# A change to a kernel

A Trainium2 kernel in raw Bass for eight cores. Each change is traced through the code before it is run; then its result is given, and at the end why.

## The inputs

From the reference program:

~~~python
D_MODEL = 1024
BATCH = 8
SEQ = 2048
DEPTH = 2
DEC_BATCH = 128
DEC_SEQ = 4
PAST_LEN = 16384
PAGE_SIZE = 128
EXPAND = 2
D_MIX = EXPAND * D_MODEL
D_A = D_MIX // 2
D_B = D_MIX - D_A
N_HEADS_A = 8
HEAD_DIM_A = D_A // N_HEADS_A
N_HEADS_B = 8
CONV_A_W = 31
CONV_B_W = 3
D_IN = 3 * D_A + 4 * D_B
RMS_EPS = 1e-6
LN_EPS = 1e-5
kernel_name = "hybrid_conformer_shortconv_decode_step"
def setup_inputs(seed: int = 0) -> dict:
    key = jax.random.key(seed)
    ks = jax.random.split(key, 14)
    f32 = jnp.float32
    x_prompt = jax.random.normal(ks[0], (BATCH, SEQ, D_MODEL), f32)
    x_sample = jax.random.normal(ks[1], (DEC_BATCH, DEC_SEQ, D_MODEL), f32)
    state_conv_a = 0.5 * jax.random.normal(ks[2], (DEPTH, DEC_BATCH, CONV_A_W - 1, D_A), f32)
    state_conv_b = 0.5 * jax.random.normal(ks[3], (DEPTH, DEC_BATCH, CONV_B_W - 1, D_B), f32)
    norm_g = 1.0 + 0.02 * jax.random.normal(ks[4], (DEPTH, D_MODEL), f32)
    w_in = jax.random.normal(ks[5], (DEPTH, D_MODEL, D_IN), f32) * D_MODEL ** -0.5
    conv_a_w = jax.random.normal(ks[6], (DEPTH, CONV_A_W, D_A), f32) * CONV_A_W ** -0.5
    conv_a_b = 0.01 * jax.random.normal(ks[7], (DEPTH, D_A), f32)
    ln_a_g = 1.0 + 0.02 * jax.random.normal(ks[8], (DEPTH, D_A), f32)
    ln_a_b = 0.01 * jax.random.normal(ks[9], (DEPTH, D_A), f32)
    conv_b_w = jax.random.normal(ks[10], (DEPTH, CONV_B_W, D_B), f32) * CONV_B_W ** -0.5
    w_out = jax.random.normal(ks[11], (DEPTH, D_MIX, D_MODEL), f32) * D_MIX ** -0.5
    final_g = 1.0 + 0.02 * jax.random.normal(ks[12], (D_MODEL,), f32)
    return {"x_prompt": x_prompt, "x_sample": x_sample,
            "state_conv_a": state_conv_a, "state_conv_b": state_conv_b,
            "norm_g": norm_g, "w_in": w_in, "conv_a_w": conv_a_w, "conv_a_b": conv_a_b,
            "ln_a_g": ln_a_g, "ln_a_b": ln_a_b, "conv_b_w": conv_b_w, "w_out": w_out,
            "final_g": final_g}
~~~

## The kernel

This version passes the check below. Parts that the changes do not touch are left out, as marked.

~~~python
from contextlib import ExitStack
import numpy as np
import concourse.bass as bass
import concourse.mybir as mybir
from concourse.bass_utils import run_bass_kernel_spmd
F32 = mybir.dt.float32
BF16 = mybir.dt.bfloat16
AF = mybir.ActivationFunctionType
ALU = mybir.AluOpType
N_CORES = 8
D = 1024
DEPTH = 2
SEQ = 2048
NS = 16
DS = 4
NSD = NS * DS
T = SEQ + NSD
KC = 8
WA = 31
WB = 3
RMS_EPS = 1e-6
LN_EPS = 1e-5
BLOCKS = [(0, 424), (424, 424), (848, 424), (1272, 424), (1696, 416)]
NB = len(BLOCKS)
BW = 424
NPL = SEQ - BLOCKS[-1][0]
NW = 10
HP = 16
HQ = NPL // 2
QN = SEQ // 2
UQ = HP + QN
UHN = (WA - 1) * NS
USW = NS * (WA - 1 + DS)
NM = 4
NT = 8
RW = BW + 4 * (NM - 1)
NR = 2
NSQ = 4
VHN = (WB - 1) * NS
VSW = NS * (WB - 1 + DS)
A, B = "A", "B"
class Rot:
    def __init__(self, ids):
        self.ids = list(ids)
        self.i = 0
    def next(self):
        v = self.ids[self.i % len(self.ids)]
        self.i += 1
        return v
def weight_order():
    order, at = [], {}
# ... lines 52 to 66 left out
W_ORDER, W_AT = weight_order()
# ... lines 68 to 80 left out
W_USER = weight_user()
def plan():
    out = []
    th, tt, d2, ac, rr, banks = Rot(range(2)), Rot(range(2)), Rot(range(2)), Rot(range(2)), Rot(range(3)), Rot(range(8))
    w = {"loaded": 0, "dead": 0}
    def add(what, *key, at=None):
        out.append((what, key, at))
    def wload(n, gate=None):
        for _ in range(n):
            if w["loaded"] < len(W_ORDER) and w["loaded"] < w["dead"] + NW:
                add("wload", w["loaded"], at=gate)
                w["loaded"] += 1
    def wneed(i):
        wload(i - w["loaded"])
    def squares(n, b):
        for kp in range(4):
            add("sq", n, b, kp)
    def sums(n, b, bank):
        for kp in range(4):
            add("ss", n, b, kp, at=bank)
    def root(n, b):
        add("rr", n, b, at=rr.next())
    def stats(n, b, bank):
        squares(n, b)
        sums(n, b, bank)
        root(n, b)
    def apply(n, b, ks=range(KC)):
        for k in ks:
            add("ha", n, b, k)
    def final(b, ks, split=False):
        for k in ks:
            if split:
                add("fscale", b, k)
                add("fmul", b, k)
            else:
                add("fin", b, k)
            if k % 2:
                add("ystore", b, k // 2)
    def norm(n, b, ks):
        if n < DEPTH:
            apply(n, b, ks)
        else:
            final(b, ks)
    def conv(h, p, bk):
        for half in range(2):
            add("conv", h, p, half, at=bk[half])
        for half in range(2):
            add("cast", h, p, half, at=bk[half])
    bd = {}
    def mean(h, b, bank):
        add("mean", h, b, at=bank)
        add("d2", h, b, at=(bank, d2.next()))
        bd[h, b] = bank
    def var(h, b, bank):
        add("var", h, b, at=bank)
    def rstd(h, b, bank):
        add("rstd", h, b, at=(bank, 2 if b == NB - 1 else b % 2))
    tt_of = {}
    def norm_tt(h, b):
        tt_of[h, b] = tt.next()
        add("tt", h, b, at=(bd[h, b], tt_of[h, b]))
    def silu(h, b):
        add("silu", h, b, at=tt_of[h, b])
    def y(h, b):
        add("y", h, b, at=tt_of[h, b])
    th_of = {}
    def tanh(h, b, bank):
        th_of[h, b] = th.next()
        add("tanh", h, b, at=(bank, th_of[h, b]))
    def glu(h, b, bank):
        add("u", h, b, at=(bank, th_of[h, b]))
        add("copy", h, b)
# ... lines 153 to 217 left out
    def late_single(b, prev2):
        if b == 0 and prev2 is not None:
            norm_tt(prev2, 4)
            silu(prev2, 4)
    def out_block(o, b, next_bank, hook=None):
        for m in range(KC):
            bk = next_bank()
            add("out", o, b, m, at=bk)
            add("add", o, b, m, at=bk)
            if hook is not None:
                hook(m)
    def samples(h):
        j = h % 8
        w["dead"] += 3
        if j == 7:
            wload(1)
        add("samp", h, 0)
        wload(1 if j == 7 else 2)
        add("samp", h, 1)
        if j < 7:
            add("hista", h + 1)
# ... lines 239 to 242 left out
        def gate(b):
            add("gate", 0, b, at=bk[b][0])
        def value_z(b):
            add("val", 0, b, at=bk[b][1])
            add("z", 0, b, at=bk[b][2])
        def evac(b):
            tanh(0, b, bk[b][0])
            glu(0, b, bk[b][1])
            add("sz", 0, b, at=bk[b][2])
# ... lines 252 to 280 left out
        wload(1, gate=("u", 0, 3))
# ... lines 282 to 299 left out
    def a_step(h, b, cur, prev, prev2):
        l, j = divmod(h, 8)
        sg, sv, sz = step_banks[b]
        def extra(at):
            if h == 1 and b == 0:
                if at == 0:
                    norm_tt(0, 0)
                    norm_tt(0, 1)
                elif at == 1:
                    silu(0, 0)
                    silu(0, 1)
                elif at == 2:
                    y(0, 0)
                    y(0, 1)
            if h == 8:
                if b < 3 and at == 2:
                    apply(1, b + 2)
                if b == 0 and at == 1:
                    squares(1, 4)
                elif b == 0 and at == 3:
                    sums(1, 4, 6)
                    root(1, 4)
        pipe(0, b, cur, prev, prev2)
        extra(0)
        add("gate", h, b, at=sg)
        tanh(h, b, sg)
        pipe(1, b, cur, prev, prev2)
        late_single(b, prev2)
        extra(1)
        add("val", h, b, at=sv)
        glu(h, b, sv)
        pipe(2, b, cur, prev, prev2)
# ... lines 332 to 340 left out
    pend = []
    def taps(h, b, acc):
        add("taps", h, b, at=acc)
    def flush():
        while pend:
            h, b = pend.pop(0)
            acc = ac.next()
            taps(h, b, acc)
            add("yb", h, b, at=acc)
    def b_step(h, b, first, mid=None):
        l, j = divmod(h, 8)
        last = b == NB - 1
        prev = 8 * l + 7
        if first:
            bz, bg, bc, bh = ((2, 3, 0, 1), (0, 1, 2, 3), (0, 1, 2, 3), (2, 3, 0, 1), (0, 1, 2, 3))[b]
            pipe(0, b, None, prev, prev - 1)
        else:
            bz, bg = banks.next(), banks.next()
        add("bz", h, b, at=bz)
        if b == 2:
            add("bhist", h)
        if first:
            pipe(1, b, None, prev, prev - 1)
        add("szb", h, b, at=bz)
        if first:
            late_single(b, prev - 1)
        add("bg", h, b, at=bg)
        add("gbz", h, b, at=bg)
        if first:
            pipe(2, b, None, prev, prev - 1)
        if pend and pend[0][1] % 2:
            flush()
        if not first:
            bc = banks.next()
        slot = th.next()
        add("bc", h, b, at=bc)
        add("cg", h, b, at=(bc, slot))
        if mid is not None:
            mid()
        if not first:
            bh = banks.next()
        add("bh", h, b, at=bh)
        if first:
            pipe(3, b, None, prev, prev - 1)
        add("v", h, b, at=(bh, slot))
        if not first:
            flush()
        pend.append((h, b))
        if last and not first:
            flush()
    add("consts")
    wload(1)
    wload(2, gate=("x", 0, 3))
    add("um")
    wload(2)
    b0_rot = ((2, 3, 6, 7, 0, 1), (0, 1, 4, 5, 6, 7, 2, 3), (0, 1, 4, 5, 2, 3), (2, 3, 4, 5, 0, 1), (0, 1, 4, 5, 6, 7, 2, 3))
    out_rot = ((0, 2, 3, 1), (1, 0, 2, 1, 0, 2, 3, 2), (3, 1, 0, 2), (0, 3, 2, 1), (2, 3, 1, 2, 3, 1, 0, 3))
    for l in range(DEPTH):
        for j in range(8):
            h = 8 * l + j
# ... lines 401 to 421 left out
        for j in range(8):
            h = 8 * l + j
            o = {0: 1, 3: 2, 7: 3}.get(j)
            wneed(W_AT[B, l, j] + (8 if o else 4))
            if j == 6 and l + 1 < DEPTH:
                add("prep", 8)
            if l == 0 and j == 1:
                add("cw_a", 1)
            if l == 0 and j in (1, 4):
                add("oacopy", j // 4)
            n = l + 1
            end = n == DEPTH
            def out_norm(b):
                if j == 7 and b == 1:
                    stats(n, 0, banks.next())
                def hook(m):
                    if j != 7 or b == 0:
                        return
                    if b == 1 and m >= 4:
                        norm(n, 0, [2 * m - 8, 2 * m - 7])
                    elif b in (2, 3) and m == 1:
                        stats(n, b - 1, banks.next())
                        if end:
                            final(b - 1, range(4), True)
                    elif b == 4 and m == 0:
                        squares(n, 3)
                        if end:
                            final(2, range(4, KC), True)
                    elif b == 4 and m == 4:
                        sums(n, 3, banks.next())
                        root(n, 3)
                        if end:
                            final(3, range(4), True)
                out_block(4 * l + o, b, banks.next, hook)
                if j == 7 and b == 3 and end:
                    final(1, range(4, KC))
                elif j == 7 and b == 4:
                    norm(n, 3 if end else 1, range(4 if end else 0, KC))
            for b in range(NB):
                if j == 0:
                    b_step(h, b, True)
                    if b == NB - 1:
                        w["dead"] += 4
                    wload(4)
                    out_block(4 * l + o, b, Rot(b0_rot[b]).next)
                    if b == 1:
                        add("astore", l)
                    if b % 2:
                        hp, bp = pend.pop(0)
                        acc = ac.next()
                        taps(hp, bp, acc)
                        add("yb", hp, bp, at=acc)
                    elif b == NB - 1:
                        flush()
                else:
                    b_step(h, b, False, (lambda: out_norm(b - 2)) if o and b >= 2 else None)
                    if b == NB - 1:
                        w["dead"] += 4
                    wload(4)
            if j == 7:
                add("bstore", l)
            if o and j:
                out_norm(NB - 2)
                out_norm(NB - 1)
            if o:
                w["dead"] += 4
    stats(DEPTH, NB - 1, banks.next())
    final(NB - 1, range(KC))
    return out
PLAN = plan()
SIGNALS = {"taps": lambda h, b: 7 if b == NB - 1 else 3, "rr": lambda n, b: 2, "rstd": lambda h, b: 2,
           "samp": lambda h, half: 6,
           "u": lambda h, b: 4 if b == NB - 1 else 1, "v": lambda h, b: 4 if b == NB - 1 else 1}
def counts():
    table, total = {}, {}
    for what, key, _ in PLAN:
        total[what] = total.get(what, 0) + SIGNALS.get(what, lambda *k: 1)(*key)
        table[(what, *key)] = total[what]
    return table
COUNT = counts()
RR_SLOT = {key: at for what, key, at in PLAN if what == "rr"}
RR_BANK = {(key[0], key[1]): at for what, key, at in PLAN if what == "ss"}
D2_SLOT = {key: at[1] for what, key, at in PLAN if what == "d2"}
class Once:
    def __init__(self, engine):
        self.engine = engine
        self.seen = {}
    def wait_ge(self, sem, value):
        if self.seen.get(sem.num, 0) < value:
            self.engine.wait_ge(sem, value)
            self.seen[sem.num] = value
def build_nc():
    nc = bass.Bass("TRN2", target_bir_lowering=False)
    es = ExitStack()
    def din(name, shape, dt=F32):
        return nc.dram_tensor(name, list(shape), dt, kind="ExternalInput").ap()
    def dout(name, shape, dt=F32):
        return nc.dram_tensor(name, list(shape), dt, kind="ExternalOutput").ap()
# ... lines 520 to 536 left out
    def sb(name, shape, dt):
        return es.enter_context(nc.sbuf_tensor(name, list(shape), dt))
    x_sb = sb("x_sb", [128, KC, T], F32)
    h_sb = sb("h_sb", [128, KC, T], BF16)
# ... lines 541 to 548 left out
    sq = sb("sq", [128, NSQ, 2, BW], BF16)
# ... lines 550 to 553 left out
    rstd_t = sb("rstd_t", [128, 3, BW], F32)
    tt_t = sb("tt_t", [128, 2, BW], F32)
    acc = sb("acc", [128, 2, BW], F32)
# ... lines 557 to 566 left out
    vecs = sb("vecs_sb", [128, 72], F32)
# ... lines 568 to 570 left out
    psum = es.enter_context(nc.psum_tensor("ps", [128, 8, 512], F32))
    stage_sem = {what: es.enter_context(nc.semaphore("s_" + what)) for what in dict.fromkeys(s[0] for s in PLAN)}
    def dma_sem(name):
        return es.enter_context(nc.semaphore("d_" + name))
# ... lines 575 to 578 left out
    vecs_in, cmat_in, cwa_in, cwb_in, histb_in, um_in = [dma_sem(n) for n in ("vecs", "cmat", "cwa", "cwb", "histb", "um")]
    y_out = [dma_sem(f"y{q}") for q in range(4)]
    a_out, b_out, copy_out = dma_sem("a_out"), dma_sem("b_out"), dma_sem("copy_out")
    def done(what, *key, less=0):
        return stage_sem[what], COUNT[(what, *key)] - less
    def weight(i):
        return w_in[i % NW], 16 * (i // NW + 1)
    def copied(h, p):
        n = 3 * h + p
        return rep_in[n % NR], 128 * (n // NR + 1)
    def bank(i, n):
        return psum[:, i, 0:n]
    def sz_slot(h, b):
        return b if b < NB - 1 else NB - 1 + h % 2
    def cols(b):
        return BLOCKS[b]
    def bias_of(h):
        return cbias[:, h:h + 1]
    def finals(b):
        return [(f, b, k) for k in range(KC) for f in ("fin", "fmul") if (f, b, k) in COUNT]
    def tensor(e):
        pe = Once(e)
        emptied = {}
        def claim(bk):
            if bk in emptied:
                pe.wait_ge(*done(*emptied[bk]))
        def project(i, l, b, bk, what):
            c0, n = cols(b)
            slot = i % NW
            pe.wait_ge(*weight(i))
            claim(bk)
            for k in range(KC):
                pe.wait_ge(*done("ha", l, b, k))
                mm = e.matmul(bank(bk, n), lhsT=wsl[:, slot, k * 128:(k + 1) * 128], rhs=h_sb[:, k, c0:c0 + n],
                              start=(k == 0), stop=(k == KC - 1))
            mm.then_inc(stage_sem[what], 1)
        for what, key, at in PLAN:
            if what == "ss":
                n, b, kp = key
                nb = cols(b)[1]
                pe.wait_ge(*done("consts"))
                if kp == 0:
                    claim(at)
                pe.wait_ge(*done("sq", n, b, kp))
                for i in range(2):
                    mm = e.matmul(bank(at, nb), lhsT=ones_s[:], rhs=sq[:, kp, i, 0:nb],
# ... lines 625 to 627 left out
            elif what == "bias":
                claim(at)
                pe.wait_ge(cmat_in, 16)
                pe.wait_ge(vecs_in, 16)
                e.matmul(psum[:, at, 0:16], lhsT=cmat[:, 0:128], rhs=vecs[:, 16:32], start=True, stop=True).then_inc(stage_sem["bias"], 1)
                emptied[at] = ("cbias",)
            elif what in ("gate", "val", "z"):
# ... lines 635 to 657 left out
            elif what == "mean":
# ... lines 659 to 669 left out
                if single:
                    pe.wait_ge(*done("cmat16"))
                    pe.wait_ge(*done("samp", h, 1))
                    mm = e.matmul(psum[:, at, NPL:cols(b)[1]], lhsT=cmat16[:], rhs=cbs[:], start=False, stop=True, skip_group_check=True)
                mm.then_inc(stage_sem["mean"], 1)
                emptied[at] = ("tt", h, b)
            elif what == "var":
                h, b = key
                nb = cols(b)[1]
                claim(at)
                pe.wait_ge(*done("d2", h, b))
                e.matmul(bank(at, nb), lhsT=ones_v[:], rhs=d2[:, D2_SLOT[h, b], 0:nb], start=True, stop=True).then_inc(stage_sem["var"], 1)
                emptied[at] = ("rstd", h, b)
            elif what == "out":
# ... lines 684 to 688 left out
                for kk in range(4):
                    pe.wait_ge(*weight(i0 + kk))
                    pe.wait_ge(*done("y" if part < 2 else "yb", 8 * l + 4 * (part % 2) + kk, b))
                for kk in range(4):
                    mm = e.matmul(bank(at, n), lhsT=wsl[:, (i0 + kk) % NW, m * 128:(m + 1) * 128], rhs=y_sb[:, kk, c0:c0 + n],
                                  start=(kk == 0), stop=(kk == 3))
                mm.then_inc(stage_sem["out"], 1)
                emptied[at] = ("add", o, b, m)
    def scalar(e):
        act = Once(e)
        root_free, th_free, sz_free, d2_free = {}, {}, {}, {}
        for what, key, at in PLAN:
            if what == "consts":
                e.dma_start(out=vecs[:], in_=vecs_d).then_inc(vecs_in, 16)
                e.dma_start(out=cmat[:], in_=cmat_d).then_inc(cmat_in, 16)
            elif what == "cw_a":
                l, = key
                if l:
                    act.wait_ge(*done("prep", 8 * l - 1))
                e.dma_start(out=cw_a[:], in_=cw_a_d[:, l]).then_inc(cwa_in, 16)
            elif what == "cw_b":
# ... lines 710 to 715 left out
            elif what == "cbias":
                act.wait_ge(*done("bias"))
                e.activation(out=cbias[:], in_=psum[:, at, 0:16], func=AF.Copy).then_inc(stage_sem["cbias"], 1)
            elif what == "sq":
                n, b, kp = key
                c0, nb = cols(b)
                if n == 0:
                    act.wait_ge(x_in[b][kp], 16)
                else:
                    act.wait_ge(*done("add", 4 * n - 1, b, 2 * kp))
                    act.wait_ge(*done("add", 4 * n - 1, b, 2 * kp + 1))
                if b:
                    act.wait_ge(*done("ss", n, b - 1, kp))
                elif n:
                    act.wait_ge(*done("samp", 8 * n - 1, 1))
                e.activation(out=sq[:, kp, :, 0:nb], in_=x_sb[:, 2 * kp:2 * kp + 2, c0:c0 + nb], func=AF.Square).then_inc(stage_sem["sq"], 1)
            elif what == "rr":
                n, b = key
                nb = cols(b)[1]
                act.wait_ge(*done("ss", n, b, 3))
                for reader in root_free.get(at, ()):
                    act.wait_ge(*done(*reader))
                e.activation(out=rstd_t[:, at, 0:nb], in_=bank(RR_BANK[n, b], nb), func=AF.Ln, bias=RMS_EPS).then_inc(stage_sem["rr"], 1)
                act.wait_ge(*done("rr", n, b, less=1))
                e.activation(out=rstd_t[:, at, 0:nb], in_=rstd_t[:, at, 0:nb], func=AF.Exp, scale=-0.5).then_inc(stage_sem["rr"], 1)
                root_free[at] = [("ha", n, b, KC - 1)] if n < DEPTH else finals(b)
            elif what == "tanh":
                h, b = key
                bk, slot = at
                n = cols(b)[1]
                act.wait_ge(*done("gate", h, b))
                if slot in th_free:
                    act.wait_ge(*done(*th_free[slot]))
                e.activation(out=th_t[:, slot, 0:n], in_=bank(bk, n), func=AF.Tanh, scale=0.5).then_inc(stage_sem["tanh"], 1)
                th_free[slot] = ("u", h, b)
            elif what == "cg":
                h, b = key
                bk, slot = at
                n = cols(b)[1]
                act.wait_ge(*done("bc", h, b))
                act.wait_ge(*done(*th_free[slot]))
                e.activation(out=th_t[:, slot, 0:n], in_=bank(bk, n), func=AF.Copy).then_inc(stage_sem["cg"], 1)
                th_free[slot] = ("v", h, b)
            elif what in ("sz", "szb"):
                h, b = key
                n = cols(b)[1]
                slot = sz_slot(h, b)
                act.wait_ge(*done("z" if what == "sz" else "bz", h, b))
                if slot in sz_free:
                    act.wait_ge(*done(*sz_free[slot]))
                e.activation(out=sz_t[:, slot, 0:n], in_=bank(at, n), func=AF.Silu).then_inc(stage_sem[what], 1)
                sz_free[slot] = ("y" if what == "sz" else "yb", h, b)
            elif what == "d2":
                h, b = key
                bk, slot = at
                n = cols(b)[1]
                act.wait_ge(*done("mean", h, b))
                act.wait_ge(*done("cbias"))
                if slot in d2_free:
                    act.wait_ge(*done(*d2_free[slot]))
                e.activation(out=d2[:, slot, 0:n], in_=bank(bk, n), func=AF.Square, bias=bias_of(h)).then_inc(stage_sem["d2"], 1)
                d2_free[slot] = ("var", h, b)
            elif what == "rstd":
                h, b = key
                bk, slot = at
                n = cols(b)[1]
                act.wait_ge(*done("var", h, b))
                for reader in root_free.get(slot, ()):
                    act.wait_ge(*done(*reader))
                e.activation(out=rstd_t[:, slot, 0:n], in_=bank(bk, n), func=AF.Ln, bias=LN_EPS).then_inc(stage_sem["rstd"], 1)
                act.wait_ge(*done("rstd", h, b, less=1))
                e.activation(out=rstd_t[:, slot, 0:n], in_=rstd_t[:, slot, 0:n], func=AF.Exp, scale=-0.5).then_inc(stage_sem["rstd"], 1)
                root_free[slot] = [("tt", h, b)]
            elif what == "silu":
                h, b = key
                n = cols(b)[1]
                act.wait_ge(vecs_in, 16)
                act.wait_ge(*done("tt", h, b))
                e.activation(out=tt_t[:, at, 0:n], in_=tt_t[:, at, 0:n], func=AF.Silu,
                             scale=vecs[:, 32 + h:33 + h], bias=vecs[:, 48 + h:49 + h]).then_inc(stage_sem["silu"], 1)
            elif what == "fscale":
                b, k = key
                c0, n = cols(b)
                act.wait_ge(*done("sq", DEPTH, b, 3))
                e.activation(out=x_sb[:, k, c0:c0 + n], in_=x_sb[:, k, c0:c0 + n], func=AF.Copy,
                             scale=vecs[:, 64 + k:65 + k]).then_inc(stage_sem["fscale"], 1)
    def vector(e):
        dve = Once(e)
        tt_free, acc_free = {}, {}
        for what, key, at in PLAN:
# ... lines 806 to 812 left out
            elif what == "ha":
                n, b, k = key
                c0, nb = cols(b)
                dve.wait_ge(vecs_in, 16)
                dve.wait_ge(*done("rr", n, b))
                if n == 0:
                    dve.wait_ge(x_in[b][k // 2], 16)
# ... lines 820 to 822 left out
                e.scalar_tensor_tensor(out=h_sb[:, k, c0:c0 + nb], in0=x_sb[:, k, c0:c0 + nb], scalar=vecs[:, 8 * n + k:8 * n + k + 1],
                                       in1=rstd_t[:, slot, 0:nb], op0=ALU.mult, op1=ALU.mult).then_inc(stage_sem["ha"], 1)
            elif what == "fin":
                b, k = key
# ... lines 827 to 831 left out
                                       in1=rstd_t[:, slot, 0:n], op0=ALU.mult, op1=ALU.mult).then_inc(stage_sem["fin"], 1)
# ... lines 833 to 850 left out
            elif what == "u":
# ... lines 852 to 866 left out
                e.scalar_tensor_tensor(out=ubuf[:, :, q0:q0 + HQ], in0=th_t[:, slot, 0:NPL].rearrange("r (p q) -> r p q", p=2), scalar=1.0,
                                       in1=bank(bk, NPL).rearrange("r (p q) -> r p q", p=2),
                                       op0=ALU.add, op1=ALU.mult).then_inc(stage_sem["u"], 1)
                if h:
                    dve.wait_ge(*done("samp", h - 1, 1))
                e.scalar_tensor_tensor(out=usam[:, UHN:USW], in0=th_t[:, slot, NPL:n], scalar=1.0, in1=psum[:, bk, NPL:n],
                                       op0=ALU.add, op1=ALU.mult).then_inc(stage_sem["u"], 1)
                if l:
                    dve.wait_ge(b_out, 32 * l)
                e.scalar_tensor_tensor(out=oa_t[:, j, 0:hw], in0=th_t[:, slot, HQ - hw:HQ], scalar=1.0, in1=psum[:, bk, HQ - hw:HQ],
                                       op0=ALU.add, op1=ALU.mult).then_inc(stage_sem["u"], 1)
                e.scalar_tensor_tensor(out=oa_t[:, j, hw:], in0=th_t[:, slot, NPL - hw:n], scalar=1.0, in1=psum[:, bk, NPL - hw:n],
                                       op0=ALU.add, op1=ALU.mult).then_inc(stage_sem["u"], 1)
            elif what == "cast":
                h, p, half = key
# ... lines 882 to 887 left out
                e.tensor_copy(cb[:, half, 0:n], bank(at, n)).then_inc(stage_sem["cast"], 1)
            elif what == "tt":
                h, b = key
                bk, slot = at
                n = cols(b)[1]
                dve.wait_ge(*done("cbias"))
                dve.wait_ge(*done("rstd", h, b))
                if slot in tt_free:
                    dve.wait_ge(*done(*tt_free[slot]))
                rs = 2 if b == NB - 1 else b % 2
                e.scalar_tensor_tensor(out=tt_t[:, slot, 0:n], in0=bank(bk, n), scalar=bias_of(h), in1=rstd_t[:, rs, 0:n],
                                       op0=ALU.add, op1=ALU.mult).then_inc(stage_sem["tt"], 1)
                tt_free[slot] = ("y", h, b)
            elif what == "y":
                h, b = key
                l, j = divmod(h, 8)
                c0, n = cols(b)
                dve.wait_ge(*done("silu", h, b))
                dve.wait_ge(*done("sz", h, b))
                o = 4 * l + j // 4
                if o:
                    dve.wait_ge(*done("out", o - 1, b, KC - 1))
                e.tensor_tensor(out=y_sb[:, j % 4, c0:c0 + n], in0=tt_t[:, at, 0:n], in1=sz_t[:, sz_slot(h, b), 0:n],
                                op=ALU.mult).then_inc(stage_sem["y"], 1)
            elif what == "add":
                o, b, m = key
                c0, n = cols(b)
                dve.wait_ge(*done("out", o, b, m))
                e.tensor_tensor(out=x_sb[:, m, c0:c0 + n], in0=x_sb[:, m, c0:c0 + n], in1=bank(at, n), op=ALU.add).then_inc(stage_sem["add"], 1)
            elif what == "astore":
                l, = key
# ... lines 919 to 933 left out
            elif what == "v":
# ... lines 935 to 944 left out
                if b < NB - 1:
                    e.tensor_tensor(out=ubuf[:, b % 2, q0:q0 + n], in0=bank(bk, n), in1=th_t[:, slot, 0:n], op=ALU.mult).then_inc(stage_sem["v"], 1)
                    continue
                e.tensor_tensor(out=ubuf[:, :, q0:q0 + HQ], in0=bank(bk, NPL).rearrange("r (p q) -> r p q", p=2),
                                in1=th_t[:, slot, 0:NPL].rearrange("r (p q) -> r p q", p=2), op=ALU.mult).then_inc(stage_sem["v"], 1)
                e.tensor_tensor(out=vsam[:, VHN:], in0=psum[:, bk, NPL:n], in1=th_t[:, slot, NPL:n], op=ALU.mult).then_inc(stage_sem["v"], 1)
                dve.wait_ge(a_out, 32 * (l + 1))
                e.tensor_tensor(out=ob_t[:, j, 0:1], in0=psum[:, bk, HQ - 1:HQ], in1=th_t[:, slot, HQ - 1:HQ], op=ALU.mult).then_inc(stage_sem["v"], 1)
                e.tensor_tensor(out=ob_t[:, j, 1:], in0=psum[:, bk, NPL - 1:n], in1=th_t[:, slot, NPL - 1:n], op=ALU.mult).then_inc(stage_sem["v"], 1)
            elif what == "taps":
                h, b = key
# ... lines 956 to 959 left out
                def tap(out, v, k, step):
                    wcol = cw_b[:, l, j, k:k + 1]
                    if k == 0:
                        ins = e.tensor_scalar_mul(out=out, in0=v, scalar1=wcol)
                    else:
                        dve.wait_ge(*done("taps", h, b, less=SIGNALS["taps"](h, b) - step))
                        ins = e.scalar_tensor_tensor(out=out, in0=v, scalar=wcol, in1=out, op0=ALU.mult, op1=ALU.add)
                    ins.then_inc(stage_sem["taps"], 1)
                dve.wait_ge(cwb_in, 16)
                if at in acc_free:
                    dve.wait_ge(*done(*acc_free[at]))
                acc_free[at] = ("yb", h, b)
                dve.wait_ge(*done("v", h, b, less=3 if b == NB - 1 else 0))
                if b == NB - 1:
                    a3 = ac[:, 0:NPL].rearrange("r (p q) -> r p q", p=2)
                    tap(a3, ubuf[:, :, q0 - 1:q0 - 1 + HQ], 0, 0)
                    tap(a3, ubuf[:, :, q0:q0 + HQ], 2, 1)
                    tap(ac[:, 0:HQ], ubuf[:, 1, q0 - 1:q0 - 1 + HQ], 1, 2)
                    tap(ac[:, HQ:NPL], ubuf[:, 0, q0:q0 + HQ], 1, 3)
# ... lines 979 to 990 left out
            elif what == "yb":
# ... lines 992 to 995 left out
                dve.wait_ge(*done("gbz", h, b))
                dve.wait_ge(*done("out", 4 * l + 1 + j // 4, b, KC - 1))
                e.tensor_tensor(out=y_sb[:, j % 4, c0:c0 + n], in0=acc[:, at, 0:n], in1=sz_t[:, sz_slot(h, b), 0:n],
                                op=ALU.mult).then_inc(stage_sem["yb"], 1)
    def gpsimd(e):
        pool = Once(e)
        for what, key, at in PLAN:
# ... lines 1003 to 1015 left out
            elif what == "samp":
# ... lines 1017 to 1019 left out
                if half == 0:
                    pool.wait_ge(hista_in[h % 2], 16 * (h // 2 + 1))
                    pool.wait_ge(*done("hist", h))
                    pool.wait_ge(*done("u", h, NB - 1, less=2))
                    if h % 8 == 0:
                        pool.wait_ge(*done("ss", h // 8, NB - 1, 3))
                if half or h:
                    pool.wait_ge(*done("samp", h - 1 + half, 1 - half))
                e.tensor_tensor(
                    out=prod[:, :, :], in0=bass.AP(u.tensor, u.offset, [list(u.ap[0]), [NS, WA], [1, 32]]),
                    in1=hista[:, h % 2, UHN:UHN + WA].unsqueeze(2).broadcast_to([128, WA, 32]), op=ALU.mult).then_inc(stage_sem["samp"], 1)
                n = WA
                step = 1
                while n > 2:
                    m = (n + 1) // 2
                    pool.wait_ge(*done("samp", h, half, less=6 - step))
                    e.tensor_tensor(out=prod[:, 0:n - m, :], in0=prod[:, 0:n - m, :], in1=prod[:, m:n, :], op=ALU.add).then_inc(stage_sem["samp"], 1)
                    n = m
                    step += 1
                pool.wait_ge(*done("samp", h, half, less=1))
                if h and half == 0:
                    pool.wait_ge(*done("mean", h - 1, NB - 1))
                e.tensor_tensor(out=cbs[:, t0:t0 + 32], in0=prod[:, 0, :], in1=prod[:, 1, :], op=ALU.add).then_inc(stage_sem["samp"], 1)
            elif what == "fmul":
                b, k = key
                c0, n = cols(b)
                pool.wait_ge(*done("fscale", b, k))
                pool.wait_ge(*done("rr", DEPTH, b))
                slot = RR_SLOT[DEPTH, b]
                e.tensor_tensor(out=x_sb[:, k, c0:c0 + n], in0=x_sb[:, k, c0:c0 + n], in1=rstd_t[:, slot, 0:n], op=ALU.mult).then_inc(stage_sem["fmul"], 1)
    def sync(e):
        sp = Once(e)
        for b, (c0, n) in enumerate(BLOCKS):
            for q in range(4):
                e.dma_start(out=x_sb[:, 2 * q:2 * q + 2, c0:c0 + n], in_=xT[:, 2 * q:2 * q + 2, c0:c0 + n]).then_inc(x_in[b][q], 16)
        for what, key, at in PLAN:
            if what == "copy":
# ... lines 1057 to 1060 left out
                slot = (3 * h + p) % NR
                sp.wait_ge(*done("u", h, b, less=3 if last else 0))
                if b % 2 == 0 and 3 * h + p >= NR:
                    hp, pp = divmod(3 * h + p - NR, 3)
                    sp.wait_ge(*done("conv", hp, pp, 1))
                for i in ((0, 1) if last else (b % 2,)):
                    for sh in range(4):
# ... lines 1068 to 1070 left out
            elif what == "hista":
                h, = key
                if h > 1:
                    sp.wait_ge(*done("samp", h - 2, 1))
                e.dma_start(out=hista[:, h % 2, :], in_=hist_a_d[:, h // 8, h % 8]).then_inc(hista_in[h % 2], 16)
            elif what == "astore":
                l, = key
                sp.wait_ge(*done("astore", l))
                e.dma_start(out=oa_p[:, l], in_=oa_t[:, :, 0:WA - 1]).then_inc(a_out, 16)
                e.dma_start(out=oa_new[:, l], in_=oa_t[:, :, WA - 1:]).then_inc(a_out, 16)
            elif what == "bstore":
                l, = key
                sp.wait_ge(*done("v", 8 * l + 7, NB - 1))
                e.dma_start(out=ob_p[:, l], in_=ob_t[:, :, 0:WB - 1]).then_inc(b_out, 16)
                e.dma_start(out=ob_new[:, l], in_=ob_t[:, :, WB - 1:]).then_inc(b_out, 16)
            elif what == "ystore":
                b, q = key
                c0, n = cols(b)
                for k in (2 * q, 2 * q + 1):
                    sp.wait_ge(*done("fmul" if ("fmul", b, k) in COUNT else "fin", b, k))
                e.dma_start(out=y_fm[:, 2 * q:2 * q + 2, c0:c0 + n], in_=x_sb[:, 2 * q:2 * q + 2, c0:c0 + n]).then_inc(y_out[q], 16)
        for q in range(4):
            sp.wait_ge(y_out[q], 16 * NB)
        sp.wait_ge(a_out, 32 * DEPTH)
        sp.wait_ge(b_out, 32 * DEPTH)
        sp.wait_ge(copy_out, 16 * DEPTH)
    block = es.enter_context(nc.Block())
    block.tensor(tensor)
    block.scalar(scalar)
# ... lines 1100 to 1104 left out
_NC_CACHE = {}
def _get_nc():
    if "nc" not in _NC_CACHE:
        _NC_CACHE["nc"] = build_nc()
    return _NC_CACHE["nc"]
def _prep_shared(norm_g, w_in, conv_a_w, conv_a_b, ln_a_g, ln_a_b, conv_b_w, w_out, final_g):
# ... lines 1111 to 1131 left out
    def pv(v):
        return np.asarray(v, f).reshape(-1, 8, 128).transpose(2, 0, 1).reshape(128, -1)
    vecs = np.ascontiguousarray(np.concatenate(
        [pv(norm_g), pv(conv_a_b), pv(ln_a_g), pv(ln_a_b), pv(np.asarray(final_g, f)[None])], axis=1))
    cmat = np.zeros((128, 160), f)
    cmat[:, 0:128] = np.eye(128, dtype=f) - f(1.0 / 128)
    cmat[:, 128:160] = 0.5 * np.tile(np.repeat(np.eye(16, dtype=f), 2, axis=1), (8, 1))
    return dict(w_in_r=w_in_r, w_out_r=w_out_r, cw_a=cw_a, cw_b=cw_b, vecs=vecs, cmat=cmat, um=um)
def _token_order():
    order = []
    for b in range(0, NB, 2):
        c0 = BLOCKS[b][0]
        c1 = c0 + 2 * BW if b + 1 < NB else SEQ
        order += list(range(c0, c1, 2)) + list(range(c0 + 1, c1, 2))
    return np.asarray(order + list(range(SEQ, T)))
# ... lines 1147 to 1195 left out
~~~

## The check

Each version is built for the chip and then run in the instruction-level simulator with its race detector on. The run must end, and the outputs must be finite and agree with the reference within bounds. A version can fail by a data race, a semaphore race, a deadlock, NaN or inf, wrong values, a read of memory that it has not written, or a refusal by the build. The simulator fills memory that was never written with NaN and refuses most reads of bytes that still belong to an earlier tile.

## Change 1, to the kernel above

~~~diff
--- before.py
+++ after.py
@@ -107,20 +107,22 @@
     def apply(n, b, ks=range(KC)):
         for k in ks:
             add("ha", n, b, k)
-    def final(b, ks, split=False):
+    early, late = Rot((2, 3)), Rot(range(4))
+    def apply_split(n, b, ks):
         for k in ks:
-            if split:
-                add("fscale", b, k)
-                add("fmul", b, k)
-            else:
-                add("fin", b, k)
-            if k % 2:
-                add("ystore", b, k // 2)
-    def norm(n, b, ks):
-        if n < DEPTH:
-            apply(n, b, ks)
-        else:
-            final(b, ks)
+            slot = (early if b < 2 else late).next()
+            add("hscale", n, b, k, at=slot)
+            add("hmul", n, b, k, at=slot)
+    def final(b, ks):
+        for k in ks:
+            add("fin", b, k)
+    def final_split(b, ks):
+        for k in ks:
+            add("fscale", b, k)
+            add("fmul", b, k)
+    def store(b):
+        for q in range(4):
+            add("ystore", b, q)
     def conv(h, p, bk):
         for half in range(2):
             add("conv", h, p, half, at=bk[half])
@@ -312,13 +314,22 @@
                     y(0, 0)
                     y(0, 1)
             if h == 8:
-                if b < 3 and at == 2:
-                    apply(1, b + 2)
-                if b == 0 and at == 1:
-                    squares(1, 4)
+                if b == 0 and at == 2:
+                    apply(1, 2, range(2))
                 elif b == 0 and at == 3:
                     sums(1, 4, 6)
+                elif b == 1 and at == 0:
+                    apply(1, 2, range(2, 5))
+                elif b == 1 and at == 1:
                     root(1, 4)
+                    apply_split(1, 3, range(5, KC))
+                elif b == 1 and at == 2:
+                    apply(1, 3, range(2))
+                elif b == 2 and at == 0:
+                    apply(1, 3, range(2, 5))
+                    apply_split(1, 4, range(5, KC))
+                elif b == 2 and at == 2:
+                    apply(1, 4, range(5))
         pipe(0, b, cur, prev, prev2)
         extra(0)
         add("gate", h, b, at=sg)
@@ -347,7 +358,7 @@
             acc = ac.next()
             taps(h, b, acc)
             add("yb", h, b, at=acc)
-    def b_step(h, b, first, mid=None):
+    def b_step(h, b, first, mid=None, pre=None):
         l, j = divmod(h, 8)
         last = b == NB - 1
         prev = 8 * l + 7
@@ -370,6 +381,8 @@
             pipe(2, b, None, prev, prev - 1)
         if pend and pend[0][1] % 2:
             flush()
+        if pre is not None:
+            pre()
         if not first:
             bc = banks.next()
         slot = th.next()
@@ -388,6 +401,65 @@
         pend.append((h, b))
         if last and not first:
             flush()
+    def last_head(l):
+        h, o, n = 8 * l + 7, 4 * l + 3, l + 1
+        end = n == DEPTH
+        def sums_root(b):
+            sums(n, b, banks.next())
+            root(n, b)
+        for b in range(NB):
+            def mid():
+                out_block(o, b - 2, banks.next)
+                squares(n, b - 2)
+            b_step(h, b, False, mid if b >= 2 else None, (lambda: sums_root(b - 3)) if b >= 3 else None)
+            if b == NB - 1:
+                w["dead"] += 4
+            wload(4)
+            if end and b == 3:
+                final_split(0, range(4, KC))
+                final(0, range(2))
+            elif end and b == 4:
+                final(0, range(2, 4))
+                store(0)
+                final_split(1, range(3, KC))
+            elif b == 3:
+                apply_split(n, 0, range(6, KC))
+                apply(n, 0, range(3))
+            elif b == 4:
+                apply(n, 0, range(3, 6))
+                apply_split(n, 1, range(5, KC))
+        add("bstore", l)
+        if end:
+            out_block(o, 3, banks.next, lambda m: sums_root(2) if m == 3 else None)
+            squares(n, 3)
+            final(1, range(3))
+            store(1)
+            final_split(2, range(3, KC))
+            def hook(m):
+                if m == 3:
+                    final(2, range(3))
+                    store(2)
+                if m == 4:
+                    sums_root(3)
+                    final_split(3, range(6, KC))
+                if m % 2:
+                    add("sq", n, 4, m // 2)
+            out_block(o, 4, banks.next, hook)
+            sums(n, 4, banks.next())
+            final(3, range(6))
+            store(3)
+            root(n, 4)
+            final(4, range(6))
+            final_split(4, range(6, KC))
+            store(4)
+        else:
+            out_block(o, 3, banks.next, lambda m: sums_root(2) if m == 3 else None)
+            squares(n, 3)
+            out_block(o, 4, banks.next, lambda m: sums_root(3) if m == 4 else None)
+            apply_split(n, 2, range(5, KC))
+            apply(n, 1, range(5))
+            squares(n, 4)
+        w["dead"] += 4
     add("consts")
     wload(1)
     wload(2, gate=("x", 0, 3))
@@ -429,34 +501,9 @@
                 add("cw_a", 1)
             if l == 0 and j in (1, 4):
                 add("oacopy", j // 4)
-            n = l + 1
-            end = n == DEPTH
-            def out_norm(b):
-                if j == 7 and b == 1:
-                    stats(n, 0, banks.next())
-                def hook(m):
-                    if j != 7 or b == 0:
-                        return
-                    if b == 1 and m >= 4:
-                        norm(n, 0, [2 * m - 8, 2 * m - 7])
-                    elif b in (2, 3) and m == 1:
-                        stats(n, b - 1, banks.next())
-                        if end:
-                            final(b - 1, range(4), True)
-                    elif b == 4 and m == 0:
-                        squares(n, 3)
-                        if end:
-                            final(2, range(4, KC), True)
-                    elif b == 4 and m == 4:
-                        sums(n, 3, banks.next())
-                        root(n, 3)
-                        if end:
-                            final(3, range(4), True)
-                out_block(4 * l + o, b, banks.next, hook)
-                if j == 7 and b == 3 and end:
-                    final(1, range(4, KC))
-                elif j == 7 and b == 4:
-                    norm(n, 3 if end else 1, range(4 if end else 0, KC))
+            if j == 7:
+                last_head(l)
+                continue
             for b in range(NB):
                 if j == 0:
                     b_step(h, b, True)
@@ -474,19 +521,15 @@
                     elif b == NB - 1:
                         flush()
                 else:
-                    b_step(h, b, False, (lambda: out_norm(b - 2)) if o and b >= 2 else None)
+                    b_step(h, b, False, (lambda: out_block(4 * l + o, b - 2, banks.next)) if o and b >= 2 else None)
                     if b == NB - 1:
                         w["dead"] += 4
                     wload(4)
-            if j == 7:
-                add("bstore", l)
             if o and j:
-                out_norm(NB - 2)
-                out_norm(NB - 1)
+                out_block(4 * l + o, NB - 2, banks.next)
+                out_block(4 * l + o, NB - 1, banks.next)
             if o:
                 w["dead"] += 4
-    stats(DEPTH, NB - 1, banks.next())
-    final(NB - 1, range(KC))
     return out
 PLAN = plan()
 SIGNALS = {"taps": lambda h, b: 7 if b == NB - 1 else 3, "rr": lambda n, b: 2, "rstd": lambda h, b: 2,
@@ -594,8 +637,14 @@
         return BLOCKS[b]
     def bias_of(h):
         return cbias[:, h:h + 1]
-    def finals(b):
-        return [(f, b, k) for k in range(KC) for f in ("fin", "fmul") if (f, b, k) in COUNT]
+    def final_of(b, k):
+        return ("fin", b, k) if ("fin", b, k) in COUNT else ("fmul", b, k)
+    def row_of(n, b, k):
+        return ("ha", n, b, k) if ("ha", n, b, k) in COUNT else ("hmul", n, b, k)
+    def root_readers(n, b):
+        return [row_of(n, b, k) if n < DEPTH else final_of(b, k) for k in range(KC)]
+    def temp(slot, n):
+        return acc[:, slot, 0:n] if slot < 2 else tt_t[:, slot - 2, 0:n]
     def tensor(e):
         pe = Once(e)
         emptied = {}
@@ -608,7 +657,7 @@
             pe.wait_ge(*weight(i))
             claim(bk)
             for k in range(KC):
-                pe.wait_ge(*done("ha", l, b, k))
+                pe.wait_ge(*done(*row_of(l, b, k)))
                 mm = e.matmul(bank(bk, n), lhsT=wsl[:, slot, k * 128:(k + 1) * 128], rhs=h_sb[:, k, c0:c0 + n],
                               start=(k == 0), stop=(k == KC - 1))
             mm.then_inc(stage_sem[what], 1)
@@ -696,7 +745,7 @@
                 emptied[at] = ("add", o, b, m)
     def scalar(e):
         act = Once(e)
-        root_free, th_free, sz_free, d2_free = {}, {}, {}, {}
+        root_free, th_free, sz_free, d2_free, temp_free = {}, {}, {}, {}, {}
         for what, key, at in PLAN:
             if what == "consts":
                 e.dma_start(out=vecs[:], in_=vecs_d).then_inc(vecs_in, 16)
@@ -738,7 +787,7 @@
                 e.activation(out=rstd_t[:, at, 0:nb], in_=bank(RR_BANK[n, b], nb), func=AF.Ln, bias=RMS_EPS).then_inc(stage_sem["rr"], 1)
                 act.wait_ge(*done("rr", n, b, less=1))
                 e.activation(out=rstd_t[:, at, 0:nb], in_=rstd_t[:, at, 0:nb], func=AF.Exp, scale=-0.5).then_inc(stage_sem["rr"], 1)
-                root_free[at] = [("ha", n, b, KC - 1)] if n < DEPTH else finals(b)
+                root_free[at] = root_readers(n, b)
             elif what == "tanh":
                 h, b = key
                 bk, slot = at
@@ -793,6 +842,18 @@
                 act.wait_ge(*done("tt", h, b))
                 e.activation(out=tt_t[:, at, 0:n], in_=tt_t[:, at, 0:n], func=AF.Silu,
                              scale=vecs[:, 32 + h:33 + h], bias=vecs[:, 48 + h:49 + h]).then_inc(stage_sem["silu"], 1)
+            elif what == "hscale":
+                n, b, k = key
+                c0, nb = cols(b)
+                act.wait_ge(*done("add", 4 * n - 1, b, k))
+                if at < 2:
+                    act.wait_ge(*done("yb", 8 * n - 1, NB - 1))
+                act.wait_ge(*done("y", 8 * n - 1, NB - 1))
+                if at in temp_free:
+                    act.wait_ge(*done(*temp_free[at]))
+                e.activation(out=temp(at, nb), in_=x_sb[:, k, c0:c0 + nb], func=AF.Copy,
+                             scale=vecs[:, 8 * n + k:8 * n + k + 1]).then_inc(stage_sem["hscale"], 1)
+                temp_free[at] = ("hmul", n, b, k)
             elif what == "fscale":
                 b, k = key
                 c0, n = cols(b)
@@ -894,6 +955,8 @@
                 dve.wait_ge(*done("rstd", h, b))
                 if slot in tt_free:
                     dve.wait_ge(*done(*tt_free[slot]))
+                if h >= 8:
+                    dve.wait_ge(*done("hmul", 1, NB - 1, KC - 1))
                 rs = 2 if b == NB - 1 else b % 2
                 e.scalar_tensor_tensor(out=tt_t[:, slot, 0:n], in0=bank(bk, n), scalar=bias_of(h), in1=rstd_t[:, rs, 0:n],
                                        op0=ALU.add, op1=ALU.mult).then_inc(stage_sem["tt"], 1)
@@ -966,6 +1029,8 @@
                         ins = e.scalar_tensor_tensor(out=out, in0=v, scalar=wcol, in1=out, op0=ALU.mult, op1=ALU.add)
                     ins.then_inc(stage_sem["taps"], 1)
                 dve.wait_ge(cwb_in, 16)
+                if h >= 8:
+                    dve.wait_ge(*done("hmul", 1, NB - 1, KC - 1))
                 if at in acc_free:
                     dve.wait_ge(*done(*acc_free[at]))
                 acc_free[at] = ("yb", h, b)
@@ -1040,6 +1105,13 @@
                 if h and half == 0:
                     pool.wait_ge(*done("mean", h - 1, NB - 1))
                 e.tensor_tensor(out=cbs[:, t0:t0 + 32], in0=prod[:, 0, :], in1=prod[:, 1, :], op=ALU.add).then_inc(stage_sem["samp"], 1)
+            elif what == "hmul":
+                n, b, k = key
+                c0, nb = cols(b)
+                pool.wait_ge(*done("hscale", n, b, k))
+                pool.wait_ge(*done("rr", n, b))
+                e.tensor_tensor(out=h_sb[:, k, c0:c0 + nb], in0=temp(at, nb), in1=rstd_t[:, RR_SLOT[n, b], 0:nb],
+                                op=ALU.mult).then_inc(stage_sem["hmul"], 1)
             elif what == "fmul":
                 b, k = key
                 c0, n = cols(b)
@@ -1087,7 +1159,7 @@
                 b, q = key
                 c0, n = cols(b)
                 for k in (2 * q, 2 * q + 1):
-                    sp.wait_ge(*done("fmul" if ("fmul", b, k) in COUNT else "fin", b, k))
+                    sp.wait_ge(*done(*final_of(b, k)))
                 e.dma_start(out=y_fm[:, 2 * q:2 * q + 2, c0:c0 + n], in_=x_sb[:, 2 * q:2 * q + 2, c0:c0 + n]).then_inc(y_out[q], 16)
         for q in range(4):
             sp.wait_ge(y_out[q], 16 * NB)
~~~

### Trace

1. Hunks in order.
- Plan helpers: `apply_split` (stages `hscale`, `hmul`, slots from `early` = 2,3 or `late` = 0..3), `final`, `final_split`, `store`. `norm` is removed.
- `a_step` for h == 8: the rows of blocks 2, 3 and 4 are spread out. `squares(1,4)` leaves, and `root(1,4)` moves to b == 1, at == 1, while `sums(1,4,6)` keeps PSUM bank 6.
- `b_step` gains `pre`. `last_head` replaces `out_norm` for j == 7.
- `row_of`, `root_readers` and `temp` are new; slots 0,1 lie in `acc`, slots 2,3 in `tt_t`. `project` waits on `row_of`, and `root_free` lists every row.
- ScalarE gets `hscale` (x_sb to temp). GpSimd gets `hmul` (temp times `rstd_t` to `h_sb`). `tt` and `taps` for h >= 8 wait for the last `hmul`. `ystore` uses `final_of`.

2. Is every row written exactly once, before its reader? For n = 1:
- Block 0: split 6,7 and apply 0-2, 3-5.
- Block 1: split 5-7, apply 0-4.
- Block 2: split 5-7, apply 0,1 at h=8 b=0 and 2-4 at b=1 at 0.
- Block 3: split 5-7 at b=1, apply 0,1 at b=1 at 2 and 2-4 at b=2 at 0.
- Block 4: split 5-7 at b=2 at 0, apply 0-4 at b=2 at 2.

Each block has k = 0..7 once, planned before its own gate at step b. `hmul` totals 2+3+3+3+3 = 14, so `done("hmul", 1, NB - 1, KC - 1)` is 14 and covers all of them. Row coverage holds.

3. Temp slots. The early rotation gives (0,6)→2, (0,7)→3, (1,5)→2, (1,6)→3, (1,7)→2. The late one gives block 2: 0,1,2; block 3: 3,0,1; block 4: 2,3,0. Each reuse waits through `temp_free` for the previous `hmul` on that slot.

Can a slot collide with `tt_t` or `acc`? `hscale` waits for `y(7,4)`, and for slots below 2 also for `yb(7,4)`, the last layer-0 readers. Slots 0 and 1 first occur for block 2, planned after the b = 4 flush that adds `yb(7,4)`, so that wait does not point forward. In the other direction, `tt` and `taps` with h >= 8 wait for 14. The `silu` that rewrites `tt_t` follows `tt`. No unordered pair is left.

4. Does `hmul` overwrite `h_sb` while B head 7 still reads it? `hmul` names only `hscale` and `rr`. `hscale(1,b,k)` waits for `add(3,b,k)`; `add` waits for `out(3,b,k)`; `out` waits for `yb(7,b)`; that comes after `taps` and `v(7,b)`, which consumes the `bh` bank. `bh` is the last projection that reads block b, and TensorE matmuls complete in program order, as the Trainium skill states. The `add` wait therefore carries the missing order.

The other hazard is layer 1's `add(4,b,m)` on the x_sb that `hscale` reads. It needs `out(4,b,m)`, which needs `y(8,b)`, which needs head 8's projection, which waits for all eight rows including the split ones. That is ordered too.

5. `rstd_t` slots. The `rr` order is unchanged, so with `Rot(range(3))` after five n = 0 roots the slots are n=1: 2,0,1,2,0 and n=2: 1,2,0,1,2.
- `rr(1,3)` on slot 2 waits for all of block 0's rows, planned in steps 3 and 4.
- `rr(1,4)` on slot 0 waits for block 1's rows, planned before head 8.
- `rr(2,3)` on slot 1 waits for block 0's finals (steps 3 and 4).
- `rr(2,4)` on slot 2 waits for block 1's finals, `fin` 0-2 and `fmul` 3-7, planned before `out_block(o, 4)`.

`root_readers` names both engines, so a GpSimd reader is not missed by a DVE count. No wait points forward in the plan.

6. `sq` and `ss` order in `last_head`. Step 2 plans `sq(n,0)`; step 3 plans `ss(n,0)` in `pre`, then `sq(n,1)` in `mid`; step 4 plans `ss(n,1)`, then `sq(n,2)`. `ss(n,2)` sits at m = 3 of out block 3, and `sq(n,3)` comes after that block. `sq(n,b)` waits for `ss(n,b-1,kp)`, so these run forward.

The exception is the final block: the hook adds `sq(2,4,0)` at m = 1 and `sq(2,4,1)` at m = 3, yet `sums_root(3)` comes only at m = 4. ScalarE then stands at `sq(2,4,0)` until TensorE reaches `ss(2,3,0)`. Does TensorE need ScalarE before that? It needs `out` for m = 0..4 (banks freed by DVE `add`s or earlier consumers) and `sq(2,3,*)`, already issued by ScalarE. On DVE, `final(2, range(3))` at m = 3 needs `rr(2,2)`, planned in out block 3 ahead of those squares. Nothing TensorE needs lies behind the stalled square. It is a stall, not a cycle.

7. End of kernel. Block 0: `fmul` 4-7, `fin` 0-3. Blocks 1 and 2: `fmul` 3-7, `fin` 0-2. Blocks 3 and 4: `fmul` 6,7, `fin` 0-5. Eight columns each. `store` gives four `ystore`s for five blocks, so each `y_out[q]` reaches 16*5 = 80, the value waited for. `fscale` waits for `sq(2,b,3)`, the last square of the block. That square itself follows the adds, so x_sb is neither stale nor overwritten early.

8. Banks for the moved sums. In `pre`, `bz` and `bg` are already drawn, and their consumers `szb` and `gbz` are planned before; `bc` is drawn afterwards. In `mid`, `cg` precedes the eight `out` banks. Each claim meets an already planned consumer.

9. `root(1,4)` now follows gate(8,1) and tanh(8,1), while bank 6 is held from the b = 0 step. If gate(8,1) used bank 6, TensorE would wait for `rr(1,4)`, which lies behind tanh(8,1) on ScalarE: a cycle. `step_banks` is left out, as is `pipe`, so this cannot be settled; no printed line places that gate in bank 6. Likewise the first `tt(8,·)` is planned in unseen lines, and it should follow h=8 b=2, where the last `hmul` is.

10. Legality and removals. `hmul` takes SBUF operands only, as GpSimd requires. A `Copy` activation with a per-partition scale is the form `fscale` already uses. `vecs_in` was awaited on ScalarE by every `silu` of layer 0, which precede `hscale`. The weight accounting is unchanged: +4 after b = 4, and +4 at the end of `last_head` for the branch that `continue` skips. Two small semaphores are added and no SBUF. Whether unseen lines of `a_step` or `first_head` still call the removed `norm` is not shown.

11. Weighing. The riskiest new access is the GpSimd write of `h_sb`, with no wait on the projections; `act.wait_ge(*done("add", 4 * n - 1, b, k))` closes it through `out` and `yb`. The waits of the shared temporaries run both ways. What remains is a possible deadlock over bank 6 in unseen lines. The forecast is a pass.

Verdict before the run: it passes the check (chance of passing: 81 in 100).

### Result

The version passed the check. It also gave the right result on a Trainium2 chip.

## Why change 1 passed

A near version deadlocked:

~~~text
DeadlockException: Deadlock detected!
simulate(): machine quiescent with 5 timeline(s) still parked — deadlock:
  Core 0: ACT waits for DVE, DVE waits for ACT.
  Core 0: ACT is stuck at I-10263 (EventSemaphore, just before kernel.py:853): s_yb (Sem145) is 38 and must be >= 40. DVE I-12893 (TensorTensor, kernel.py:1062) would add 1, but comes 10 instructions after I-12883, where DVE is stuck; 41 more instructions would add to it.
[cut]
~~~

From that version to this one:

~~~diff
--- before.py
+++ after.py
@@ -108,8 +108,8 @@
         for k in ks:
             add("ha", n, b, k)
-    temps = Rot(range(4))
+    early, late = Rot((2, 3)), Rot(range(4))
     def apply_split(n, b, ks):
         for k in ks:
-            slot = temps.next()
+            slot = (early if b < 2 else late).next()
             add("hscale", n, b, k, at=slot)
             add("hmul", n, b, k, at=slot)
@@ -847,5 +847,6 @@
                 c0, nb = cols(b)
                 act.wait_ge(*done("add", 4 * n - 1, b, k))
-                act.wait_ge(*done("yb", 8 * n - 1, NB - 1))
+                if at < 2:
+                    act.wait_ge(*done("yb", 8 * n - 1, NB - 1))
                 act.wait_ge(*done("y", 8 * n - 1, NB - 1))
                 if at in temp_free:
~~~

The easiest place to break was the borrowing of `acc` and `tt_t` as temporaries while B head 7 still runs. `acc` is free only after `yb(7, 4)`, the 40th increment of `yb` (8 heads of 5 blocks), but `apply_split(n, 0, range(6, KC))` is planned after `b_step` for b = 3, when `flush` has planned yb only through `(7, 2)`, count 38.

The near version took slots from `Rot(range(4))` and made every `hscale` wait for `yb(7, 4)`. Its message matches: ACT is parked with `s_yb` at 38 and needs 40, and DVE waits for ACT. DVE's exact wait is not printed. The message places it ahead of the 39th `yb`, `yb(7, 3)`, which the b = 4 step plans after `szb` and `gbz`; likely `gbz(7, 4)` stands there for `szb(7, 4)`, planned behind that `hscale`. The 40th is out of reach in any case: `yb(7, 4)` follows `v(7, 4)`, which reads the `th_t` slot that `cg(7, 4)` writes on ScalarE behind the same `hscale`.

Here `(early if b < 2 else late).next()` confines blocks 0 and 1 to slots 2 and 3 in `tt_t`, and `if at < 2:` drops the yb wait for them. Of the two waits for old readers they keep only `y(7, 4)`, which the `out` matmuls of B head 0's step already awaited. Slots 0 and 1 first occur for block 2, planned after `yb(7, 4)`. In the other direction `tt` and `taps` with h >= 8 wait for the 14th `hmul`. The deciding rule comes from the code: on an in-order engine a wait must not name work that depends on later work of that engine.

The trace in hindsight. Step 3 decided it: it lists the early slots as 2 and 3, limits the `yb` wait to slots below 2, and notes that those first occur for block 2, after `yb(7,4)` is planned. That is the near version's fault, closed. 

Step 4's order for `h_sb`, which step 11 ranked riskiest, also holds. Step 9 rested on left-out lines, `step_banks` and the place of the first `tt(8,·)`. The pass settles that no deadlock arises there, and that no call to the removed `norm` breaks the build (step 10).

To carry over. When a change borrows buffers as temporaries on an in-order engine, check for each slot that the count awaited for its old reader is planned, and reachable, before the borrowing instruction and does not depend on that engine's later work.
